# A change to a kernel

A Trainium2 kernel in raw Bass. Each change is traced through the code before it is run; then its result is given, and at the end why.

## The inputs

From the reference program:

~~~python
D_MODEL = 1024
BATCH = 1
SEQ = 512
DEPTH = 1
EPS = 1e-6
N_MOD = 6
CONV_WIDTH = D_MODEL
CONV_KERNEL = 31
MLSTM_HEADS = 4
MLSTM_HEAD_DIM = D_MODEL // MLSTM_HEADS
MLSTM_WIDTH = MLSTM_HEADS * MLSTM_HEAD_DIM
QK_CONV = 4
CHUNK = 64
D_FF = ((8 * D_MODEL + 3 * 256 - 1) // (3 * 256)) * 256
N_GLU = 2 * CONV_WIDTH
N_QK = 2 * MLSTM_WIDTH
N_V = MLSTM_WIDTH
N_O = MLSTM_WIDTH
N_IF = 2 * MLSTM_HEADS
N_MERGE = 2 * D_MODEL
N_IN = N_GLU + N_QK + N_V + N_O + N_IF + N_MERGE
IN_SPLITS = (N_GLU, N_GLU + N_QK, N_GLU + N_QK + N_V, N_GLU + N_QK + N_V + N_O,
             N_GLU + N_QK + N_V + N_O + N_IF)
F_BIAS_OFFSET = N_GLU + N_QK + N_V + N_O + MLSTM_HEADS
PLE_DIM = 256
D_MIX = D_MODEL
RET_HEADS = 4
RET_HEAD_DIM = 128
RET_WIDTH = RET_HEADS * RET_HEAD_DIM
RET_CHUNK = 128
MLA_HEADS = 8
MLA_NOPE_DIM = 64
MLA_ROPE_DIM = 32
MLA_QK_DIM = MLA_NOPE_DIM + MLA_ROPE_DIM
MLA_V_DIM = 64
MLA_WIDTH = MLA_HEADS * MLA_V_DIM
MLA_Q_LORA = 384
MLA_KV_LORA = 256
def setup_inputs(seed=0):
    out = dict(first_inputs(seed))
    for name, value in second_inputs(seed + 1).items():
        if name != "x":
            out[name + "_2"] = value
    return out
def setup_inputs(seed=0):
    import zlib
    import numpy as np
    out = dict(_drawn_inputs(seed))
    spreads = {}
    factors = {'conv_dw_b': 7.233,
     'conv_ln_b': 8.0,
     'b_conv_pw': 8.0,
     'qk_conv_b': 8.0,
     'mlstm_norm_g': 3.301,
     'mla_q_norm_2': 6.58,
     'mla_kv_norm_2': 4.16,
     'ple_norm_2': 3.585,
     'b_ple_gate_2': 8.0,
     'ret_gn_w_2': 8.0}
    for name, (base, spread) in spreads.items():
        noise = np.random.default_rng([zlib.crc32(name.encode()), seed]).standard_normal(out[name].shape)
        drawn = base * np.exp(spread * noise) if base else spread * noise
        out[name] = __import__('jax').numpy.asarray(drawn.astype(out[name].dtype))
    for name, factor in factors.items():
        out[name] = (out[name] * factor).astype(out[name].dtype)
    return out
~~~

## The kernel

This version passes the check below. Parts that the changes do not touch are left out, as marked.

~~~python
from contextlib import ExitStack
import numpy as np
import concourse.bass as bass
from concourse import mybir
ALU = mybir.AluOpType
ACT = mybir.ActivationFunctionType
AX = mybir.AxisListType
F32 = mybir.dt.float32
F32R = mybir.dt.float32r
I32 = mybir.dt.int32
D, S, T = 1024, 512, 4
NF = 2816
# ... lines 13 to 17 left out
VEC = {}
# ... lines 19 to 23 left out
    VEC[_name] = _at
    _at += _n
NVEC = _at
# ... lines 27 to 38 left out
        self.free = [(first + i, ()) for i in range(n)]
    def take(self):
        return self.free.pop(0)
    def give(self, i, *labels):
        self.free.append((i, labels))
class Signals:
    def __init__(self, make, known):
        self.make, self.known = make, known
        self.sems, self.count, self.now = {}, {}, {}
# ... lines 48 to 51 left out
    def up(self, name, *labels, by=1):
        self.count[name] = self.count.get(name, 0) + by
        for label in labels:
            assert label not in self.now, label
            self.now[label] = (name, self.count[name])
        return self.sem(name), by
    def at(self, *label):
        if not self.known:
            return None
        name, value = self.known[label]
        return self.sem(name), value
# ... lines 63 to 65 left out
    def wait_ge(self, *pairs):
        for pair in pairs:
            if pair is None:
                continue
            sem, value = pair
            if self.had.get(sem, 0) < value:
                self.had[sem] = value
                self.e.wait_ge(sem, value)
def plan():
    steps = []
    def add(name, *args):
        steps.append((name, args))
    main, misc, tmp = Ring(0, 4), Ring(4, 4), Ring(0, NT)
# ... lines 79 to 92 left out
    lo_engine = ["dve"]
# ... lines 94 to 102 left out
        lo_engine[0] = eng or was
        while W["cut"] < W["finished"] + W["ahead"] + more:
            split()
        lo_engine[0] = was
# ... lines 107 to 113 left out
    side, spare, later_ops = [], [], []
    rate, due, tick = [0, 0], [0.0], [0]
    def step(n=1):
        for _ in range(n):
# ... lines 118 to 126 left out
        for _ in range(min(n, len(spare))):
            spare.pop(0)()
    def between():
        while later_ops and later_ops[0][0] <= tick[0]:
            later_ops.pop(0)[1]()
        tick[0] += 1
# ... lines 133 to 140 left out
    def gemm(src, tile_no, kt, acts, evac):
        b, free = main.take()
        g = new_tile()
        k0 = 0
        while k0 < kt:
            kn = min(CHUNK, kt - k0)
            n = take(src, tile_no, k0 * 128, kn * 128)
            for ka in range(0, kn, 4):
                kb = min(ka + 4, kn)
                add("hl", b, acts, n, ka * 128, k0 + ka, k0 + kb, free)
# ... lines 151 to 154 left out
            last = k0 + kn == kt
            add("lo", b, acts, n, 0, k0, k0 + kn, last, [("unit", n)] + [("tile", g)] * last)
# ... lines 157 to 164 left out
    def small(src, unit, count, kt, acts, evac):
        st = {}
        def tile(c):
            if c == 0:
                st["n"] = take(src, unit, 0, count * kt * 128)
# ... lines 170 to 172 left out
            add("hl", b, acts, n, c * kt * 128, 0, kt, free)
            if c == count - 1:
                ready(more=1)
            add("lo", b, acts, n, c * kt * 128, 0, kt, True, [("tile", g)] + [("unit", n)] * (c == count - 1))
            if c == count - 1:
                done()
            main.give(b, *evac(unit * count + c, b, g))
            between()
        return [lambda c=c: tile(c) for c in range(count)]
    def gemms(jobs, acts, together=2, hook=None, feed=None):
        group = []
        for src, tile_no, evac, then in jobs[:together]:
            b, free = main.take()
            group.append([b, free, take(src, tile_no, 0, 1024), new_tile(), evac, then])
        for k in range(9):
            if feed:
                feed(k)
            for b, free, n, g, _, _ in group:
                if k < 8:
                    add("hl", b, acts, n, k * 128, k, k + 1, free)
                if k:
                    add("lo", b, acts, n, (k - 1) * 128, k - 1, k, k == 8,
# ... lines 195 to 199 left out
        if hook:
# ... lines 201 to 204 left out
            gemm(src, tile_no, 8, acts, lambda b, g: held.append((b, g)))
            next(parts, None)
            group.append([held[0][0], (), None, held[0][1], evac, then])
        for b, _, _, g, evac, then in group:
# ... lines 209 to 218 left out
    def gemm_tok(src, block, kt, acts, evac):
        banks = [main.take() for _ in range(T)]
        g = new_tile()
        for k0 in range(0, kt, 2):
            n = take(src, block, k0 * 512, 1024)
            for k in range(2):
                last = k0 + k == kt - 1
                add("tok", banks, acts, n, k, k0 + k, last, [("unit", n)] * (k == 1) + [("tile", g)] * last)
# ... lines 227 to 235 left out
    class SumSq:
# ... lines 237 to 239 left out
        def add(self, src, after, scale=None, eng="dve"):
            if self.n == 0:
                add("square", self.name, 0, self.a, self.free, src, after, scale)
                self.t = ("sq", self.name, 0)
            else:
                j, free = tmp.take()
                add("square", self.name, self.n, j, free, src, after, scale)
                add("sum", self.name, self.n, self.a, j, self.t, eng)
                self.t = ("ss", self.name, self.n)
                tmp.give(j, self.t)
            self.n += 1
            return ("sq", self.name, self.n - 1)
        def columns(self):
            b, bfree = misc.take()
            add("columns", self.name, self.a, b, bfree, self.t)
# ... lines 255 to 260 left out
    def spread(name, src, after):
        i, free = tmp.take()
        b, bfree = misc.take()
        add("spread", name, src, i, free, b, bfree, after)
        tmp.give(i, ("rows", name))
        return b
    def root_of(ss, width):
        b = ss.columns()
# ... lines 269 to 271 left out
    def rows_of(ss, width):
        return spread(ss.name, ("small", root_of(ss, width)), [("rs", ss.name)])
# ... lines 274 to 279 left out
    def normed(name, n, b, after):
# ... lines 281 to 284 left out
        def second(i):
            add("normlo", name, i, js[i])
            tmp.give(js[i], ("hi", name, i), ("lo", name, i))
# ... lines 288 to 290 left out
    mod_a, mod_b, mod_c = misc.take(), misc.take(), misc.take()
    for p in range(4):
        add("ada_load", p)
        if p < 2:
            load()
            load()
    csil, gmix = keepc(8), keepc(8)
    add("csil", csil)
    ss = SumSq("x0")
# ... lines 300 to 362 stand in the diff
        if i == 1:
            total["j"], free = tmp.take()
            add("conv_sum", 1, total["j"], 0, 1, free)
            return
        add("conv_sum", i - 1, total["j"], None, i - 1, ())
        add("conv_sum", i, total["j"], None, i, ())
    def glu(i):
        pending = {}
        def keep(b, g):
            pending["v"] = (b, g)
            return None
        def evac(b, g):
# ... lines 375 to 381 stand in the diff
        def product(v, j):
            add("glu_mul", i, v, j)
            if i % 2:
                spare.extend(sums)
                sums.clear()
                if i < 7:
                    sums.append(lambda: conv_sum(i))
                spare.extend([lambda z=z, j=j: add("tap", i - 1 + z, j)
                             for j in range(31) for z in range(2)])
# ... lines 391 to 403 left out
        j, free = tmp.take()
# ... lines 405 to 411 left out
    def decays():
        k1, free = tmp.take()
        fence("decay")
        add("decay_begin", k1, free, mus)
        for t in range(T):
            add("decay", t, k1, mus)
            yield
        tmp.give(k1, ("decay", 3))
        add("decay_rows")
        for _ in range(6):
            yield
        b, free = misc.take()
        add("decay_cols", b, free, cb, gd)
        misc.give(b, ("cb",), ("gd",))
    side.append(decays())
# ... lines 427 to 430 left out
    def qk_tile(h, z, i, toks, after):
        def evac(b, g):
# ... lines 433 to 436 left out
            def silu():
                add("qk_silu", h, z, j, after)
                tmp.give(j, ("qk", h, z))
                toks.append(("qk", h, z))
            later_ops.append((tick[0] + 1, silu))
            return [("xp", h, z)]
        return evac
# ... lines 444 to 449 stand in the diff
        mb, free = misc.take()
        jm, freem = tmp.take()
        add("m_rows", h, mb, free, jm, freem)
        misc.give(mb, ("m_rows", h))
        yield
        off, weigh = 0, None
        for k in range(T):
# ... lines 457 to 465 left out
            yield
# ... lines 467 to 470 left out
        for t in range(T):
# ... lines 472 to 474 left out
            yield
        cols = [scratch(24), scratch(8)] + [scratch(4) for _ in range(5)]
# ... lines 477 to 479 left out
        for _ in range(5):
            yield
# ... lines 482 to 487 left out
    for h in range(4):
# ... lines 489 to 495 left out
        side.append(attend(h, toks))
# ... lines 497 to 504 left out
    for n, (first, i) in enumerate([(32, i) for i in range(6)] + [(48, i) for i in range(6)] +
# ... lines 506 to 510 left out
    fence("gc")
    conv_sum(7)
    def gc_evac(i):
        def evac(b, g):
            add("gc", i, b, g)
            return [("gc", i)]
        return evac
    def layer_norm():
        for _ in range(3):
            yield
        b, free = misc.take()
# ... lines 522 to 530 left out
        for _ in range(7):
            yield
        r = root_of(ss, D)
        yield
        yield
        b = spread("ln", ("small", r), [("rs", "ln")])
        for z in range(8):
            add("ln_out", z, b)
            if z % 3 == 2:
                yield
# ... lines 541 to 548 stand in the diff
        def evac(b, g):
            j, free = tmp.take()
            add("pw", i, b, g, j, free)
# ... lines 552 to 558 stand in the diff
    ss = SumSq("x1")
    def out_evac(i):
        def evac(b, g):
            add("out", i, b, g)
            ss.add(("XT", i), [("x", 1, i)])
            return [("x", 1, i)]
        return evac
    gemms([("w_out", i, out_evac(i), lambda: ada_more(2 if ada_at[0] < 24 else 0)) for i in range(8)], "z", 0)
    gffn, gg = keepc(8), keepc(8)
    add("gains", gffn, gg)
    def ffn_up(which, acts, names, hook=None):
        jobs = []
        def part(i):
# ... lines 572 to 576 left out
            def evac(b, g):
                add("up", which, i, b, g, pend["j"])
                tmp.give(pend["j"], ("hi", f"m{which}", i), ("lo", f"m{which}", i))
# ... lines 580 to 583 left out
        if which == 1:
            jobs = [(*job[:3], lambda: ada_more(1 if ada_at[0] < 32 else 0)) if n % 2 else job
                    for n, job in enumerate(jobs)]
# ... lines 587 to 590 left out
    def rotary():
        j, free = tmp.take()
        k, free2 = tmp.take()
        add("rot_load", j, free)
        yield
        add("rot_pos", j, k, free2)
        fence("rot")
        for z in range(2):
            for m in range(2):
                add("rot_turns", z, m, j, k)
                yield
                add("rot_less", z, m, j)
                yield
            yield
            add("rot_sin", z)
            yield
            add("rot_cos", z, j)
            yield
            add("rot_cos2", z)
            yield
# ... lines 611 to 623 left out
    side.append(rotary())
# ... lines 625 to 629 left out
    def final_rows():
        b1 = ss1.columns()
        b2 = ss2.columns()
# ... lines 633 to 639 left out
        yield
        yield
        b = spread("fin", ("keep", rcol), [("rcol",)])
        add("fin_rows", b)
        misc.give(b, ("rrow", 1))
        yield
        b = spread("x2", ("small", r1), [("rs", "x2")])
        for i in range(8):
# ... lines 648 to 650 left out
            yield
# ... lines 652 to 656 left out
    side.append(final_rows())
# ... lines 658 to 671 left out
        j, free = tmp.take()
# ... lines 673 to 694 left out
    def latent_norm(ss, n, name):
        yield
        r = root_of(ss, 128 * n)
        yield
        yield
        normed(name, n, spread(ss.name, ("small", r), [("rs", ss.name)]), [])
    side.append(latent_norm(ssq, 3, "cq"))
    side.append(latent_norm(sskv, 2, "kv"))
# ... lines 703 to 712 left out
    for u in range(4):
        for product in small("w_uq", u, 2, 3, "cq", q_evac):
            product()
    for product in small("w_uk", 0, 4, 2, "kv", k_evac):
        product()
# ... lines 718 to 726 left out
        b, free = misc.take()
# ... lines 728 to 733 left out
        b, free = misc.take()
# ... lines 735 to 759 left out
        b, free = main.take()
# ... lines 761 to 811 left out
        b, free = misc.take()
# ... lines 813 to 819 left out
            after = ss.add(("bank", b), [("tile", g)], eng="pool" if i < 7 else "dve")
# ... lines 821 to 837 left out
    e_products = [product for u in range(2) for product in small("w_pp", u, 4, 2, "p", e_evac)]
# ... lines 839 to 844 left out
    b = spread("mix", ("small", r), [("rs", "mix")])
# ... lines 846 to 855 left out
    def ffn_rows():
        r = root_of(ss, D)
        yield
        b = spread("x4", ("small", r), [("rs", "x4")])
        add("rrow2", b)
        misc.give(b, ("rrow", 2))
        b = sse.columns()
# ... lines 863 to 873 left out
    def e_rows():
        yield
        b = spread("e", ("keep", ecol), [("ecol",)])
# ... lines 877 to 888 left out
def program(nc, A, out, known):
    steps, units = plan()
    ctx = ExitStack()
    with ctx:
        G = Signals(lambda name: ctx.enter_context(nc.semaphore(name)), known)
        up, at = G.up, G.at
        def each(labels):
            return [at(*label) for label in labels]
# ... lines 897 to 899 left out
        P_ = [ctx.enter_context(nc.psum_tensor(f"bank{i}", [128, 512], F32)) for i in range(8)]
# ... lines 901 to 908 left out
        V_ = place("vecs", o, [128, NVEC]); o += (NVEC * 4 + 31) // 32 * 32
        C_ = place("consts", o, [128, NCONST]); o += (NCONST * 4 + 31) // 32 * 32
        ONES = place("ones", o, [128, 128]); o += 512
        SM = place("small", o, [128, 256]); o += 1024
        KEEP = place("kept", o, [128, 176]); o += 704
        MOD = place("mod", o, [128, 48]); o += 192
# ... lines 915 to 918 left out
        SPH.append(place("sph_first", o, [128, 1024], F32R))
        SPL.append(place("spl_first", o + 4128, [128, 1024], F32R))
# ... lines 921 to 924 left out
        B = o
# ... lines 926 to 937 left out
        ADA = [place(f"ada{i}", B + 17344 + 4096 * i, [128, 2, 512]) for i in range(16)]
# ... lines 939 to 970 left out
        def vec(name, i, p=slice(0, 128)):
            return V_[p, VEC[name] + i:VEC[name] + i + 1]
# ... lines 973 to 976 left out
        def keep(a, n):
            return KEEP[:, a:a + n]
        def token(t):
            return slice(t * 128, (t + 1) * 128)
# ... lines 981 to 986 left out
        def columns_of(src, n):
# ... lines 988 to 992 left out
            if kind == "var":
                return sm(i, 2 * n).rearrange("p (n two) -> p n two", two=2)[:, :, 1]
            return sm(i, n)
        def slot(n):
            return n if n <= NSPL else (n - 1) % NSPL
# ... lines 998 to 1004 stand in the diff
            return SPH[slot(n)][:, 0:units[n][3]]
        def spl(n):
            return SPL[slot(n)][:, 0:units[n][3]]
        lo_of = {n: eng for name, (n, *eng) in ((s, a) for s, a in steps if s == "split") for eng in eng}
        def fenced(name, *engines):
            return [at("fence", name, e) for e in engines or ("PE", "ACT", "DVE", "POOL")]
        block = ctx.enter_context(nc.Block())
        newest = {}
        def follow(engine):
            def up_(name, *labels):
                pair = up(name, *labels)
                newest[engine] = (name, G.count[name])
# ... lines 1017 to 1020 left out
        def run(program_of):
            for name, args in steps:
                if name in program_of:
                    program_of[name](*args)
        @block.sync
        def _(e):
            w = Waited(e, G)
            def begin():
                e.dma_start(C_[:], A["consts"]).then_inc(*up("d_consts", ("consts",), by=16))
                e.dma_start(V_[:], A["vecs"]).then_inc(*up("d_vecs", ("vecs",), by=16))
# ... lines 1031 to 1036 left out
                if n >= NRAW:
                    w.wait_ge(at("wh", n - NRAW), at("wl", n - NRAW))
                e.dma_start(raw(n), A[name][tile, :, first:first + size]).then_inc(
                    *up(f"d_raw{n % NRAW}", ("raw", n), by=16))
            def ada_load(p):
                for z in range(4):
# ... lines 1043 to 1052 stand in the diff
                e.dma_start(VB[:], A["b_v"].broadcast_to([128, 1024])).then_inc(*up("d_vb", ("vb",), by=16))
                e.dma_start(SEL[:], A["sel"]).then_inc(*up("d_sel", ("sel",), by=16))
            def rot_load(j, free):
                w.wait_ge(*each(free))
                e.dma_start(TMP[j][:].bitcast(I32), A["pos"].broadcast_to([128, S])).then_inc(
                    *up("d_pos", ("pos",), by=16))
            def w2_begin():
                w.wait_ge(*fenced("w2"))
# ... lines 1061 to 1065 left out
            def p_load():
                w.wait_ge(*fenced("wo"))
# ... lines 1068 to 1071 left out
            def e_reload():
                w.wait_ge(*fenced("er"), at("e_spilt"))
# ... lines 1074 to 1079 left out
            run({"begin": begin, "load": load, "ada_load": ada_load, "ada_more": ada_more, "v_begin": v_begin, "rot_load": rot_load,
# ... lines 1081 to 1083 left out
        def _(e):
            w = Waited(e, G)
            up, fence = follow("PE")
            def hl(b, acts, n, col, ka, kb, free):
# ... lines 1088 to 1096 left out
            def lo(b, acts, n, col, ka, kb, last, labels):
                low = HALVES[acts][1]
                for k in range(ka, kb):
                    q = slice(col + (k - ka) * 128, col + (k - ka + 1) * 128)
                    w.wait_ge(at("lo", acts, k))
                    m = e.matmul(P_[b][:], sph(n)[:, q], low[:, k, :], start=False, stop=last and k == kb - 1)
                if labels:
                    m.then_inc(*up("s_product", *labels))
            def tok(banks, acts, n, k, kk, last, labels):
                hi, low = HALVES[acts]
                half = slice(k * 512, (k + 1) * 512)
                w.wait_ge(at("wl", n), at("hi", acts, kk), at("lo", acts, kk))
                for t in range(T):
# ... lines 1110 to 1112 left out
                    e.matmul(P_[b][:], hi[:, kk, token(t)], sph(n)[:, half], start=kk == 0, stop=False)
                    e.matmul(P_[b][:], hi[:, kk, token(t)], spl(n)[:, half], start=False, stop=False)
                    m = e.matmul(P_[b][:], low[:, kk, token(t)], sph(n)[:, half], start=False, stop=last)
                if labels:
                    m.then_inc(*up("s_product", *labels))
            def columns(name, a, b, bfree, after):
                w.wait_ge(at(*after), at("ones"), *each(bfree))
                for t in range(T):
                    m = e.matmul(P_[b][:, t:t + 1], TMP[a][:, token(t)], ONES[:, 0:1], start=True, stop=True)
                m.then_inc(*up("s_column", ("cols", name)))
            def spread(name, src, i, free, b, bfree, after):
                w.wait_ge(at("ones"), *each(bfree))
                for t in range(T):
# ... lines 1126 to 1135 stand in the diff
                w.wait_ge(at("ada", 8 * cb + 7), at("ones"), *each(free))
                for i in range(8):
                    m = e.matmul(P_[b][:, i:i + 1], ACC[:, token(i)], ONES[:, 0:1], start=True, stop=True)
                m.then_inc(*up("s_column", ("ada_cols", cb)))
            def decay_cols(b, free, cb, gd):
                w.wait_ge(at("rowc", 9), at("m_true"), at("consts"), *each(free))
# ... lines 1142 to 1144 left out
                for t in range(T):
                    m = e.transpose(bank[:, 40 + 4 * t:44 + 4 * t], IR[:, token(t)], IDENT[0:4, 0:4])
# ... lines 1147 to 1150 left out
            def score(h, k, s, b, free, j, freej, jm, cb):
                wide = (T - k) * 128
                w.wait_ge(*[at("qk", h, z) for z in range(4)], *each(free))
                e.matmul(P_[b][:, 0:wide], QK[:, s, 2, token(k)], QK[:, s, 0, k * 128:512], start=True, stop=False)
                e.matmul(P_[b][:, 0:wide], QK[:, s, 3, token(k)], QK[:, s, 1, k * 128:512], start=False,
# ... lines 1156 to 1162 left out
            def turn(h, d, b, free):
                w.wait_ge(at("htn", h), *each(free))
                for t in range(T):
                    m = e.transpose(P_[b][:, token(t)], HT[:, t, token(d)], IDENT)
# ... lines 1167 to 1170 left out
            def mla_score(h, t, b, free, j, freej, mx, nmx, rsum):
# ... lines 1172 to 1174 left out
                e.matmul(P_[b][:, 0:wide], QH[:, h, token(t)], KH[:, h, 0:wide], start=True, stop=True).then_inc(
                    *up("s_score", ("mla_mm", h, t)))
            def mla_turn(h, t, b, free, j):
                w.wait_ge(at("mla_exp", h, t), *each(free))
                for k in range(t + 1):
                    m = e.transpose(P_[b][:, token(k)], TMP[j][:, token(k)], IDENT)
# ... lines 1181 to 1188 left out
            def ret_score(h, k, off, b, free):
                wide = (T - k) * 128
                w.wait_ge(at("rq", h), at("rk", h), *each(free))
                e.matmul(P_[b][:, 0:wide], RK[:, h % 2, token(k)], RQ[:, h % 2, k * 128:512], start=True,
                         stop=True).then_inc(*up("s_score", ("ret_mm", h, k)))
            def ret_value(h, t, b, free):
                w.wait_ge(at("rs_sc", h, t), at("rv", T - 1), *each(free))
                for k in range(t + 1):
                    c0 = SC_OFF[k] + (t - k) * 128
                    m = e.matmul(P_[b][:, token(t)], SC2[:, c0:c0 + 128], RV[:, k, token(h)], start=k == 0,
                                 stop=k == t)
                m.then_inc(*up("s_value", ("ret_v", h, t)))
            def rg(i, b, g, j, free, b2, free2):
                w.wait_ge(at("ry", i), *each(free2))
                for t in range(T):
                    m = e.transpose(P_[b2][:, token(t)], RY[:, t, token(i)], IDENT)
                m.then_inc(*up("s_turned", ("ry_tr", i)))
            def mix_mla(i, b, free):
                w.wait_ge(at("mo", 2 * i + 1), *each(free))
# ... lines 1208 to 1214 stand in the diff
                 "mix_mla": mix_mla, "fence": fence})
        @block.scalar
        def _(e):
            w = Waited(e, G)
            up, fence = follow("ACT")
            def split(n, eng):
# ... lines 1221 to 1224 left out
            def csil(a):
                w.wait_ge(at("vecs"))
                e.activation(keep(a, 8), V_[:, VEC["c"]:VEC["c"] + 8], ACT.Silu).then_inc(*up("s_ada_a", ("csil",)))
# ... lines 1228 to 1238 left out
            def gates(b, g, j, free, k, free2):
                p = slice(32, 36)
                z, y = TMP[j], TMP[k]
                w.wait_ge(at("tile", g), *fenced("v"))
# ... lines 1243 to 1263 left out
            def qk_silu(h, z, j, after):
                w.wait_ge(at("qk_conv", h, z, 3), *fenced("qk"), *each(after))
# ... lines 1266 to 1269 left out
            def score(h, k, s, b, free, j, freej, jm, cb):
                w.wait_ge(at("dm", h, k), at("m_rows", h), at("cb"), *each(freej))
                for t in range(k, T):
                    n = sum(T - i for i in range(k)) + t - k
                    src = TMP[j][:, 0:128] if t == k else TMP[jm][:, token(t)]
                    e.activation(TMP[j][:, token(t - k)], src, ACT.Exp, bias=KEEP[:, cb + 4 * n + h:cb + 4 * n + h + 1],
# ... lines 1276 to 1281 left out
            def turn(h, d, b, free):
                w.wait_ge(at("hm_tr", h, d), *fenced("qk"))
# ... lines 1284 to 1289 left out
            def gc(i, b, g):
                w.wait_ge(at("tile", g), *fenced("gc"))
                e.activation(GC[:, i, :], P_[b][:], ACT.Sigmoid, bias=vec("b_mg", i)).then_inc(
                    *up("s_gate", ("gc", i)))
# ... lines 1294 to 1296 left out
            def ln_out(z, b):
# ... lines 1298 to 1300 left out
                w.wait_ge(at("ln_act", z), *fenced("gc"))
                e.activation(AH[:, z, :], CO[:, z, :], ACT.Copy).then_inc(*up("s_cut_a", ("hi", "a", z)))
            def pw(i, b, g, j, free):
                w.wait_ge(at("merged_in", i), *fenced("pw"))
                e.activation(HH[:, i, :], TMP[j][:], ACT.Copy).then_inc(*up("s_cut_a", ("hi", "z", i)))
            def norm(name, i, j, free, b, after):
                w.wait_ge(at("norm", name, i))
                if name in ("n1", "n2"):
                    shift = MOD[:, SHIFT[name] + i:SHIFT[name] + i + 1]
                    if name == "n2":
                        w.wait_ge(*fenced("f1"), at("modb", 1))
# ... lines 1312 to 1327 left out
            def up_(which, i, b, g, j):
                w.wait_ge(at("up_done", which, i))
                w.wait_ge(*fenced(f"f{which}"))
                e.activation(MH[:, i, :], TMP[j][:], ACT.Copy).then_inc(*up("s_cut_a", ("hi", f"m{which}", i)))
            def rot_sin(z):
                sn = TRIG[:, 2 * z + 1, :]
                w.wait_ge(at("rot_clip", z), *fenced("rot"))
# ... lines 1335 to 1340 left out
            def down1(i, b, g, gg):
                w.wait_ge(at("x", 2, i), at("gg"), *fenced("d1"))
                e.activation(HH[:, i, :], XT[:, i, :], ACT.Copy, scale=keep(gg + i, 1)).then_inc(
                    *up("s_cut_a", ("hi", "n3", i)))
            def rv(t, b, g, rcol):
                w.wait_ge(at("tile", g), at("rcol"), *fenced("w2"))
                e.activation(RV[:, t, :], P_[b][:], ACT.Copy, scale=keep(rcol + t, 1)).then_inc(
                    *up("s_rv", ("rv", t)))
            def q_copy(i, b, g):
                w.wait_ge(at("tile", g), *fenced("q"))
                e.activation(QH[0:64, i, :], P_[b][0:64, :], ACT.Copy).then_inc(*up("s_qkv", ("q_copy", i)))
            def k_copy(i, b, g):
                w.wait_ge(at("tile", g), *fenced("w2"))
# ... lines 1354 to 1361 left out
            def mla_score(h, t, b, free, j, freej, mx, nmx, rsum):
# ... lines 1363 to 1365 left out
                e.activation(TMP[j][:, 0:wide], P_[b][:, 0:wide], ACT.Exp, bias=sm(nmx, 1), scale=SCALE,
                             accum_out=KEEP[:, a:a + 1]).then_inc(*up("s_weight", ("mla_exp", h, t)))
# ... lines 1368 to 1378 left out
            def mix_ret():
                for h in range(4):
                    w.wait_ge(at("rg", h), *fenced("mix"))
# ... lines 1382 to 1389 left out
            def emb(i, b, g):
                w.wait_ge(at("tile", g), *fenced("wo"))
                e.activation(EE[:, i, :], P_[b][:], ACT.Copy).then_inc(*up("s_qkv", ("e", i)))
            def pf_hi(i):
                w.wait_ge(at("x", 4, i), *fenced("e"))
# ... lines 1395 to 1403 left out
            run({"split": split, "csil": csil, "square": square, "rsqrt": rsqrt, "glu": glu, "gates": gates, "decay_cols": decay_cols, "qk": qk,
                 "qk_silu": qk_silu, "m_rows": m_rows, "score": score, "vals": vals, "turn": turn,
                 "gate_mul": gate_mul, "gc": gc, "ln_mean": ln_mean, "ln_out": ln_out, "pw": pw, "norm": norm,
# ... lines 1407 to 1411 left out
        def _(e):
# ... lines 1413 to 1429 left out
            def spread(name, src, i, free, b, bfree, after):
                r = columns_of(src, T)
                w.wait_ge(*each(after), *each(free), at("consts"))
                for t in range(T):
                    e.tensor_scalar(TMP[i][:, token(t)], IDENT, r[:, t:t + 1], None, ALU.mult).then_inc(
                        *up("s_scale", ("diag", name, t)))
            def mod_sum(p, first, last, acc):
                wide = TMP[acc[0]][:]
                for k in range(first, last):
                    x, s = ADA[4 * p + k // 2][:, k % 2, :], KEEP[:, k:k + 1]
                    w.wait_ge(at("ada_w", p, k // 2))
                    if k == 0:
                        w.wait_ge(at("csil"), *each(acc[1]))
                        ins = e.tensor_scalar(wide, x, s, None, ALU.mult)
                    else:
# ... lines 1445 to 1458 stand in the diff
                                       ALU.mult).then_inc(*up("s_ada", ("gmix", p)))
            def ada(u):
                k, s = u % 8, KEEP[:, u % 8:u % 8 + 1]
                w.wait_ge(at("more", u))
                if k == 0:
# ... lines 1464 to 1470 stand in the diff
                    ins = e.scalar_tensor_tensor(ACC[:], MORE[more(u)][:], s, ACC[:], ALU.mult, ALU.add)
                ins.then_inc(*up("s_ada", ("ada", u)))
            def ada_columns(cb, b, free):
                part = slice(16 + 8 * cb, 24 + 8 * cb)
                w.wait_ge(at("ada_cols", cb), at("vecs"))
                e.tensor_tensor(MOD[:, part], P_[b][:, 0:8], V_[:, VEC["b_ada"] + 16 + 8 * cb:VEC["b_ada"] + 24 + 8 * cb],
                                ALU.add).then_inc(*up("s_ada", ("modb", cb)))
# ... lines 1478 to 1481 left out
            def tap(i, j):
                src = CP[:, i, j:j + 512]
                wt = V_[:, VEC["dw_w"] + i * 31 + j:VEC["dw_w"] + i * 31 + j + 1]
                if j == 0:
                    w.wait_ge(at("conv_in", i), at("zpad", 0), at("mod_cols", 3))
# ... lines 1487 to 1501 left out
            def v(blk, t, b, g):
                half = slice(blk * 512, (blk + 1) * 512)
                w.wait_ge(at("tile", g), at("vb"), *fenced("v"))
# ... lines 1505 to 1507 left out
            def gates(b, g, j, free, k, free2):
                p = slice(32, 36)
                w.wait_ge(at("gate", 4), *fenced("v"))
                e.scalar_tensor_tensor(LF[:], TMP[j][p, :], 0.0, TMP[k][p, :], ALU.min, ALU.subtract).then_inc(
                    *up("s_decay", ("lf",)))
            def decay(t, k1, mus):
                q, last = token(t), slice((t + 1) * 128 - 1, (t + 1) * 128)
                m0, m1 = KEEP[0:4, mus + t:mus + t + 1], KEEP[0:4, mus + t + 1:mus + t + 2]
# ... lines 1516 to 1526 left out
                e.tensor_tensor(m1, MROW[:, last], BR[:, last], ALU.add).then_inc(*up("s_decay", ("decay", t)))
            def decay_rows():
                n = 0
                for k in range(T):
                    for t in range(k, T):
                        if t == k:
                            w.wait_ge(at("decay", 3))
                            ins = e.tensor_copy(ROWC[:, n, :], CR[:, token(k)])
# ... lines 1535 to 1544 left out
            def qk(h, z, i, s, b, g, j, free, xp_free):
                for k in range(1, 4):
                    wt = V_[:, VEC["qk_w"] + 4 * i + k:VEC["qk_w"] + 4 * i + k + 1]
# ... lines 1548 to 1550 left out
            def score(h, k, s, b, free, j, freej, jm, cb):
                w.wait_ge(at("m_rows", h), at("consts"), *each(freej))
                e.tensor_tensor(TMP[j][:, 0:128], TMP[jm][:, token(k)], MBIG, ALU.add).then_inc(
# ... lines 1554 to 1561 left out
            def head_norm(h, cols, gd):
# ... lines 1563 to 1569 left out
                var = sm(ag, 8).rearrange("p (t two) -> p t two", two=2)[:, :, 1]
# ... lines 1571 to 1600 left out
            def pw(i, b, g, j, free):
                w.wait_ge(at("tile", g), at("gc", i), *each(free))
                e.scalar_tensor_tensor(TMP[j][:], P_[b][:], vec("b_pw", i), GC[:, i, :], ALU.add, ALU.mult).then_inc(
                    *up("s_merge", ("pw", i)))
                w.wait_ge(at("pw", i), at("hm", 2, i))
                e.tensor_tensor(TMP[j][:], TMP[j][:], HM[:, i, :], ALU.add).then_inc(*up("s_merge", ("merged_in", i)))
                w.wait_ge(at("hi", "z", i), *fenced("pw"))
                e.tensor_tensor(HL[:, i, :], TMP[j][:], HH[:, i, :].bitcast(F32), ALU.subtract).then_inc(
                    *up("s_cut", ("lo", "z", i)))
            def out_(i, b, g):
                w.wait_ge(at("tile", g), at("x", 0, i), at("modb", 0))
                e.scalar_tensor_tensor(XT[:, i, :], P_[b][:], MOD[:, 16 + i:17 + i], XT[:, i, :], ALU.mult,
                                       ALU.add).then_inc(*up("s_x", ("x", 1, i)))
            def gains(gffn, gg):
                w.wait_ge(at("modb", 2), at("vecs"))
                e.scalar_tensor_tensor(keep(gffn, 8), MOD[:, 32:40], 1.0, V_[:, VEC["g_ffn"]:VEC["g_ffn"] + 8],
                                       ALU.add, ALU.mult).then_inc(*up("s_scale", ("gffn",)))
                e.tensor_tensor(keep(gg, 8), V_[:, VEC["g_fin"]:VEC["g_fin"] + 8],
                                V_[:, VEC["g_pre"]:VEC["g_pre"] + 8], ALU.mult).then_inc(*up("s_scale", ("gg",)))
            def norm(name, i, j, free, b, after):
                if name == "n1":
                    x, col = XT[:, i, :], KEEP[:, GMIX + i:GMIX + i + 1]
                    w.wait_ge(at("rows", "x0"), at("x", 0, i), at("gmix", i // 2))
                elif name == "n2":
                    x, col = XT[:, i, :], KEEP[:, GFFN + i:GFFN + i + 1]
                    w.wait_ge(at("rows", "x1"), at("x", 1, i), *each(after))
                elif name == "cq":
# ... lines 1628 to 1635 left out
            def normlo(name, i, j):
# ... lines 1637 to 1640 left out
                if name in ("n1", "n2"):
                    shift = MOD[:, SHIFT[name] + i:SHIFT[name] + i + 1]
                    if name == "n2":
                        w.wait_ge(*fenced("f1"), at("modb", 1))
# ... lines 1645 to 1648 left out
                ins.then_inc(*up("s_cut", ("lo", name, i)))
# ... lines 1650 to 1669 left out
            def rot_turns(z, m, j, k):
                ang, kk = TRIG[:, 2 * z, :], TMP[j][:]
                by = (2048.0, 1.0)[m]
                if m == 0:
                    w.wait_ge(at("rot_pos"), at("consts"), *fenced("rot"))
# ... lines 1675 to 1713 left out
            def down1_lo(i, gg):
                w.wait_ge(at("hi", "n3", i), *fenced("d1"))
                e.scalar_tensor_tensor(HL[:, i, :], XT[:, i, :], keep(gg + i, 1), HH[:, i, :].bitcast(F32), ALU.mult,
                                       ALU.subtract).then_inc(*up("s_cut", ("lo", "n3", i)))
# ... lines 1718 to 1731 left out
            def fin_x(i, b):
                w.wait_ge(at("rows", "x2"), at("x", 2, i), at("lo", "n3", i), at("ss", "x2", 7), at("ss", "x2g", 7))
                e.scalar_tensor_tensor(XT[:, i, :], XT[:, i, :], vec("g_fin", i), P_[b][:], ALU.mult,
                                       ALU.mult).then_inc(*up("s_x", ("x", 3, i)))
            def latent(name, i, b, g):
                w.wait_ge(at("tile", g), at("rrow", 1), *fenced("w2"))
                e.tensor_tensor(TILES[name][:, i, :], P_[b][:], RROW[:], ALU.mult).then_inc(
                    *up("s_latent", ("latent", name, i)))
            def rope_rows(name, dst, b, after, j, free, k, free2):
                to = KR[64:96, :] if dst[0] == "KR" else QH[64:96, dst[1], :]
                w.wait_ge(*each(after), at("sin", 1), at("cos", 1), *each(free), *each(free2))
                w.wait_ge(*fenced("w2" if dst[0] == "KR" else "q"))
# ... lines 1744 to 1763 left out
            def k_rope():
                w.wait_ge(at("kr"), *fenced("w2"))
                for h in range(1, 8, 2):
                    e.tensor_copy(KH[64:96, h, :], KR[64:96, :]).then_inc(*up("s_qkv_d", ("kh_rope", h)))
            def mla_score(h, t, b, free, j, freej, mx, nmx, rsum):
                wide = (t + 1) * 128
                w.wait_ge(at("mla_mm", h, t))
                e.tensor_tensor(P_[b][:, token(t)], P_[b][:, token(t)], MNEG, ALU.add).then_inc(
# ... lines 1772 to 1792 left out
            def ret_stats(h, b, stats, aggs):
                w.wait_ge(at("ret_v", h, 3))
                for t in range(T):
                    e.bn_stats(sm(stats + 6 * t, 6), P_[b][:, token(t)]).then_inc(*up("s_head_d", ("ret_st", h, t)))
# ... lines 1797 to 1825 left out
            def branch(name, i, b, after):
                w.wait_ge(at(*after), *fenced("wo" if name == "MIXO" else "d2"))
# ... lines 1828 to 1836 left out
            def pf_lo(i):
                w.wait_ge(at("hi", "n4", i))
                e.scalar_tensor_tensor(HL[:, i, :], XT[:, i, :], vec("g_pf", i), HH[:, i, :].bitcast(F32), ALU.mult,
                                       ALU.subtract).then_inc(*up("s_cut", ("lo", "n4", i)))
# ... lines 1841 to 1856 left out
            def pg(i, b, g, j, free):
                w.wait_ge(at("pg_gate", i), at("es", i))
                e.tensor_tensor(TMP[j][:], TMP[j][:], EE[:, i, :], ALU.mult).then_inc(*up("s_x", ("pg_mul", i)))
                w.wait_ge(at("pg_mul", i), at("x", 5, i), at("lo", "x2", i))
                e.tensor_tensor(XT[:, i, :], XT[:, i, :], TMP[j][:], ALU.add).then_inc(*up("s_x", ("x", 6, i)))
            run({"split": split, "sum": total, "rsqrt": rsqrt, "spread": spread,
                 "mod_sum": mod_sum, "mod_tiles": mod_tiles, "ada": ada, "ada_columns": ada_columns, "glu_mul": glu_mul, "tap": tap, "conv_sum": conv_sum, "v": v, "gates": gates, "decay": decay,
# ... lines 1864 to 1876 left out
        def _(e):
            w = Waited(e, G)
            up, fence = follow("POOL")
            def begin():
                e.memset(ONES[:], 1.0).then_inc(*up("s_set", ("ones",)))
# ... lines 1882 to 1892 left out
            def v_begin():
                w.wait_ge(*fenced("v"))
                e.memset(VT[:, :, :, 256:257], 1.0).then_inc(*up("s_set", ("v_ones",)))
            def decay_begin(k1, free, mus):
                w.wait_ge(*each(free))
                e.memset(TMP[k1][0:4, 0:128], 1.0).then_inc(*up("s_set", ("one_row",)))
                w.wait_ge(*fenced("decay"))
                e.memset(KEEP[0:4, mus:mus + 1], 0.0).then_inc(*up("s_set", ("mu0",)))
# ... lines 1901 to 1916 left out
            def rope_full(name, h, b, g, j, free, k, free2):
                to = (RQ if name == "rq" else RK)[:, h % 2, :]
                w.wait_ge(at("turned", name, h, 2), *fenced("w2"))
# ... lines 1920 to 1940 left out
def _several(w, c):
    t = _tiles(w)
    n, _, k = t.shape
# ... lines 1944 to 1950 left out
def layout(x):
# ... lines 1952 to 1957 left out
    ada = x["w_ada"][0].reshape(8, 128, 6, 1024)
# ... lines 1959 to 2040 left out
~~~

## The check

Each version is built for the chip and then run in the instruction-level simulator with its race detector on. The run must end, and the outputs must be finite and agree with the reference within bounds. A version can fail by a data race, a semaphore race, a deadlock, NaN or inf, wrong values, a read of memory that it has not written, or a refusal by the build. The simulator fills memory that was never written with NaN and refuses most reads of bytes that still belong to an earlier tile.

## Change 1, to the kernel above

~~~diff
--- before.py
+++ after.py
@@ -300,63 +300,55 @@
     for i in range(8):
         ss.add(("XT", i), [("x", 0, i)])
     b0 = rows_of(ss, D)
-    turn_free = [mod_a[1], mod_c[1]]
     accs = {}
     def mod_sum(p, first, last):
         if first == 0:
             accs[p] = tmp.take()
+            add("mod_far", p, mod_a[0], mod_a[1])
         add("mod_sum", p, first, last, accs[p])
-        if last == 8:
-            add("mod_cols", p, accs[p][0], (mod_a[0], mod_c[0])[p % 2], turn_free[p % 2])
-            tmp.give(accs[p][0], ("mod_cols", p))
     def mod_pair(p):
-        add("mod_tiles", p, (mod_a[0], mod_c[0])[p % 2])
-        turn_free[p % 2] = [("mod", p)]
+        add("mod_cols", p, accs[p][0], mod_c[0], mod_c[1])
+        tmp.give(accs[p][0], ("mod_cols", p))
+        add("mod_tiles", p, mod_a[0], mod_c[0])
         js = [tmp.take() for _ in range(2)]
         for z in range(2):
             add("norm", "n1", 2 * p + z, *js[z], b0, [])
         for z in range(2):
             add("normlo", "n1", 2 * p + z, js[z][0])
             tmp.give(js[z][0], ("hi", "n1", 2 * p + z), ("lo", "n1", 2 * p + z))
-    mod_sum(0, 0, 8)
-    lo_engine[0] = "pool"
+    mod_sum(0, 0, 6)
     split()
     split()
-    lo_engine[0] = "dve"
-    mod_sum(1, 0, 4)
     mod_pair(0)
+    mod_sum(1, 0, 3)
     def mod_feed(k):
         p = k // 2
         if k % 2 == 0 and p < 3:
-            mod_sum(p + 1, 4, 8)
+            mod_sum(p + 1, 3, 6)
             if p < 2:
-                mod_sum(p + 2, 0, 4)
+                mod_sum(p + 2, 0, 3)
         if k % 2 and p < 3:
             mod_pair(p + 1)
         if k == 6:
             W["ahead"] = NSPL - 1
             misc.give(b0, ("norm", "n1", 7))
-            misc.give(mod_a[0], *turn_free[0])
-            misc.give(mod_c[0], *turn_free[1])
+            misc.give(mod_a[0], ("mod", 3))
+            misc.give(mod_c[0], ("mod", 3))
             misc.give(mod_b[0], *mod_b[1])
     def ada_more(count):
         for u in ada_left:
-            if u + 6 < 24:
-                add("ada_more", u + 6)
-            elif u in (22, 23):
-                add("ada_more", u + 2)
-            elif 24 <= u < 30:
-                add("ada_more", u + 2)
-        ada_left.clear()
-        for _ in range(count):
-            u = ada_at[0]
-            ada_at[0] += 1
-            add("ada", u)
-            ada_left.append(u)
             if u % 8 == 7:
                 b, free = misc.take()
                 add("ada_columns", u // 8, b, free)
                 misc.give(b, ("modb", u // 8))
+            nxt = u + 2 if u < 6 or 22 <= u < 30 else u + 6 if 8 <= u < 18 else None
+            if nxt:
+                add("ada_more", nxt)
+        ada_left.clear()
+        for _ in range(count):
+            add("ada", ada_at[0])
+            ada_left.append(ada_at[0])
+            ada_at[0] += 1
     ada_at, ada_left = [0], []
     total = {}
     def conv_sum(i):
@@ -375,7 +367,10 @@
             j, free = tmp.take()
             v, gv = pending["v"]
             add("glu", i, b, g, j, free)
-            later_ops.append((tick[0] + 1, lambda: product(v, j)))
+            if i < 7:
+                later_ops.append((tick[0] + 1, lambda: product(v, j)))
+            else:
+                product(v, j)
             tmp.give(j, ("conv_in", i))
             main.give(v, ("conv_in", i))
             return [("glu_gate", i)]
@@ -444,6 +439,7 @@
     def attend(h, toks):
         while len(toks) < 4:
             yield
+        yield
         yield
         yield
         s = (h + 1) % 2
@@ -541,8 +537,11 @@
         misc.give(b, ("ln_mul", 7))
     rate[:] = [1, 0]
     side.append(layer_norm())
+    add("ada_more", 0)
+    add("ada_more", 1)
     for i in range(8):
         gemm("w_in", 40 + i, 8, "n1", gc_evac(i))
+        ada_more(1)
     flush()
     fence("pw")
     def pw_evac(i):
@@ -552,7 +551,7 @@
             tmp.give(j, ("hi", "z", i), ("lo", "z", i))
             return [("pw", i)]
         return evac
-    for u in range(6):
+    for u in range(8, 14):
         add("ada_more", u)
     gemms([("w_pw", i, pw_evac(i), lambda: ada_more(1)) for i in range(8)], "a")
     rate[:] = [0, 0]
@@ -998,7 +997,7 @@
         def slot_before(n):
             return n - NSPL - (n <= 2 * NSPL)
         def more(u):
-            return (u + 4) % 6 if u < 24 else u % 2
+            return (u - 6) % 6 if 8 <= u < 24 else u % 2
         def raw(n):
             return RAW[n % NRAW][:, 0:units[n][3]]
         def sph(n):
@@ -1043,10 +1042,12 @@
                     e.dma_start(ADA[4 * p + z][:], A["w_ada1"][p, z]).then_inc(
                         *up(f"d_ada{p}{z}", ("ada_w", p, z), by=16))
             def ada_more(u):
-                if u < 6:
+                if u < 2:
+                    w.wait_ge(*fenced("gc"))
+                elif 8 <= u < 12:
                     w.wait_ge(*fenced("pw"))
                 else:
-                    w.wait_ge(at("ada", u - 6 if u < 24 else u - 2))
+                    w.wait_ge(at("ada", u - 6 if 8 <= u < 26 else u - 2))
                 e.dma_start(MORE[more(u)][:], A["w_ada2"][u]).then_inc(*up(f"d_more{more(u)}", ("more", u), by=16))
             def v_begin():
                 w.wait_ge(*fenced("v"))
@@ -1126,10 +1127,18 @@
                     w.wait_ge(at("diag", name, t))
                     m = e.matmul(P_[b][:, token(t)], ONES[:], TMP[i][:, token(t)], start=True, stop=True)
                 m.then_inc(*up("s_rows", ("rows", name)))
+            def columns_of_pair(p):
+                return [2 * p + z % 2 + 8 * (z // 2) for z in range(4)]
+            def mod_far(p, b, free):
+                w.wait_ge(at("csil"), at("ada_w", p, 3), *each(free))
+                for z, et in enumerate(columns_of_pair(p)):
+                    for k in range(2):
+                        m = e.matmul(P_[b][:, et:et + 1], ADA[4 * p + 3][:, k, token(z)], KEEP[:, 6 + k:7 + k],
+                                     start=k == 0, stop=k == 1)
+                m.then_inc(*up("s_column", ("mod_far", p)))
             def mod_cols(p, acc, b, free):
-                w.wait_ge(at("mod_near", p, 7), at("ones"), *each(free))
-                for z in range(4):
-                    et = 2 * p + z % 2 + 8 * (z // 2)
+                w.wait_ge(at("mod_near", p, 5), at("ones"), *each(free))
+                for z, et in enumerate(columns_of_pair(p)):
                     m = e.matmul(P_[b][:, et:et + 1], TMP[acc][:, token(z)], ONES[:, 0:1], start=True, stop=True)
                 m.then_inc(*up("s_column", ("mod_cols", p)))
             def ada_columns(cb, b, free):
@@ -1208,7 +1217,7 @@
                 for t in range(T):
                     m = e.transpose(P_[b][:, token(t)], MO[:, t, token(i)], IDENT)
                 m.then_inc(*up("s_turned", ("mo_tr", i)))
-            run({"hl": hl, "lo": lo, "tok": tok, "columns": columns, "spread": spread, "mod_cols": mod_cols,
+            run({"hl": hl, "lo": lo, "tok": tok, "columns": columns, "spread": spread, "mod_far": mod_far, "mod_cols": mod_cols,
                  "ada_columns": ada_columns, "decay_cols": decay_cols, "m_rows": m_rows, "score": score,
                  "vals": vals, "turn": turn, "ln_mean": ln_mean, "mla_score": mla_score, "mla_turn": mla_turn,
                  "mla_value": mla_value, "ret_score": ret_score, "ret_value": ret_value, "rg": rg,
@@ -1445,14 +1454,16 @@
                         w.wait_ge(at("mod_near", p, k - 1))
                         ins = e.scalar_tensor_tensor(wide, x, s, wide, ALU.mult, ALU.add)
                     ins.then_inc(*up("s_ada", ("mod_near", p, k)))
-            def mod_tiles(p, b):
+            def mod_tiles(p, far, near):
                 p2 = slice(2 * p, 2 * p + 2)
                 def two(x, first):
                     return x[:, first:first + 16].rearrange("p (a b) -> p a b", a=2)[:, :, p2]
                 g8 = GMIX + 2 * p
-                w.wait_ge(at("mod_cols", p), at("vecs"))
-                e.tensor_tensor(two(MOD, 0), two(P_[b], 0), two(V_, VEC["b_ada"]), ALU.add).then_inc(
-                    *up("s_ada", ("mod", p)))
+                w.wait_ge(at("mod_far", p), at("vecs"))
+                e.tensor_tensor(two(MOD, 0), two(P_[far], 0), two(V_, VEC["b_ada"]), ALU.add).then_inc(
+                    *up("s_ada", ("mod_half", p)))
+                w.wait_ge(at("mod_half", p), at("mod_cols", p))
+                e.tensor_tensor(two(MOD, 0), two(MOD, 0), two(P_[near], 0), ALU.add).then_inc(*up("s_ada", ("mod", p)))
                 w.wait_ge(at("mod", p))
                 e.scalar_tensor_tensor(KEEP[:, g8:g8 + 2], MOD[:, 8 + 2 * p:10 + 2 * p], 1.0,
                                        V_[:, VEC["g_mix"] + 2 * p:VEC["g_mix"] + 2 * p + 2], ALU.add,
@@ -1464,7 +1475,7 @@
                     if u:
                         w.wait_ge(at("ada_cols", u // 8 - 1))
                     else:
-                        w.wait_ge(*fenced("pw"))
+                        w.wait_ge(*fenced("gc"))
                     ins = e.tensor_scalar(ACC[:], MORE[more(u)][:], s, None, ALU.mult)
                 else:
                     w.wait_ge(at("ada", u - 1))
~~~

### Trace

1. The diff, hunk by hunk.
- Plan 300: the k range is split. DVE sums k 0 to 5 into a TMP slot, and PE does k 6 and 7 through `mod_far` into bank `mod_a`. `mod_cols` always writes `mod_c`, and `turn_free` is removed. The two first splits move off "pool". In `ada_more`, `ada_columns` is deferred by one call and there is a new `nxt` rule.
- 375: for i = 7, `product` is called at once.
- 444: one more `yield`.
- 541: loads 0 and 1, and `ada_more(1)` after each gc gemm.
- 552: loads 8 to 13 replace loads 0 to 5.
- 998: a new `more(u)` slot map.
- 1043: new waits for the MORE loads.
- 1126 and 1208: PE `mod_far`, and `mod_cols` waits on `mod_near` 5.
- 1445: `mod_tiles` reads two banks and has a new label `mod_half`.
- 1464: `ada(0)` waits on fence "gc".

2. Banks. `misc = Ring(4, 4)`, so `mod_a`, `mod_b`, `mod_c` are banks 4, 5, 6 and `b0` is bank 7. The frees of `mod_a`, `mod_b` and `mod_c` are the initial `()`, so `each(free)` in `mod_far` and `mod_cols` waits on nothing for every p. Before the change, `turn_free[p % 2] = [("mod", p)]` made `mod_cols(p+2)` wait for the DVE read of the same bank, and consecutive pairs alternated between banks 4 and 6. That wait is gone.

3. Step order: mod_far 0, mod_sum(0,0,6), split, split, mod_cols 0, mod_tiles 0, norms, mod_far 1, mod_sum(1,0,3). The feed then adds:
- k=0: mod_sum(1,3,6), mod_far 2, mod_sum(2,0,3).
- k=1: mod_cols 1, mod_tiles 1.
- k=2: mod_sum(2,3,6), mod_far 3, mod_sum(3,0,3).
- k=3: pair 2; k=4: mod_sum(3,3,6); k=5: pair 3.

The PE queue is therefore far 0, cols 0, far 1, far 2, hl k=0, cols 1, and so on. The DVE queue is sum 0, splits, tiles 0, norms, sum 1, sum 2 in part, tiles 1.

4. Does the PE write of bank 4 in `mod_far(1)` stay apart from the DVE read of bank 4 in `mod_tiles(0)`? `mod_far` waits on `at("csil"), at("ada_w", p, 3), *each(free)`: an ACT signal, a DMA signal and nothing from DVE. The PE instruction before it, `mod_cols(0)`, waits on `("mod_near", 0, 5)`, which DVE raises before `mod_tiles(0)`. The DVE read `two(P_[far], 0)` waits only on `at("mod_far", p), at("vecs")` with p = 0. No semaphore orders the read against far 1 or far 2 in either direction.

5. Columns. `columns_of_pair(0)` is [0, 1, 8, 9], p=1 gives [2, 3, 10, 11], p=2 gives [4, 5, 12, 13]. `two(P_[far], 0)` for p=0 reads columns 0, 1, 8, 9. The bytes are disjoint, but both sides cover all 128 partitions of bank 4. The Trainium skill, "PSUM — Partial Sum Buffer", states that two engines on one bank and quadrant collide even at disjoint columns, and that guarding goes by bank, not by address. This pair is an unordered bank conflict.

6. Is overlap only theoretical? After `mod_near(0,5)`, PE runs four one-column matmuls into bank 6 and then eight into bank 4 once `ada_w(1,3)` has landed. DVE runs two splits and then reads bank 4. Far 1 and far 2 fall in that same window, depending on DMA arrival. The same gap recurs: far 3 follows cols 1 and hl k=1 on PE, and hl k=1 waits on the high half of n1 tile 1, produced before `mod_tiles(1)`. Nothing printed orders far 3 against the read in `mod_tiles(1)`.

7. Bank 6. `mod_cols(1)` waits on `("mod_near", 1, 5)`, raised by a DVE instruction later than `mod_tiles(0)`. Between them DVE executes `w.wait_ge(at("mod", p))`, so the read of bank 6 has completed. `mod_cols(2)` waits on `mod_near(2,5)`, issued at k=2 after `mod_tiles(1)` at k=1. That chain closes bank 6, and p=3 follows the same pattern.

8. Accumulation in `mod_far`. Each column runs `start=k == 0` and then `stop=k == 1` back to back, so no two groups are open at once. The next start clears bits and leaves the data in place. The sum over k 6 and 7 of `ADA[4p+3][:, k, token(z)]` transposed times `KEEP[:, 6+k]` matches `ADA[4 * p + k // 2][:, k % 2, :]` at k = 6, 7. Operands are [128,128] and [128,1] in SBUF, in fp32 if `place` defaults to it; its definition is left out. The values add up: far plus bias, plus near.

9. `mod_tiles`. Each `tensor_tensor` takes one PSUM input, which is legal. The second waits on `mod_half` and `mod_cols`. Both banks return with `("mod", 3)`, which follows both reads.

10. ADA reuse. `tap` at j=0 waits on `("mod_cols", 3)`. PE runs far 3 before cols 3, and matmuls complete in order, so the new PE reads of ADA are covered wherever that wait guards the region.

11. Loads of MORE. The loads are:
- 0 and 1 directly; u 0 to 5 give 2 to 7.
- 8 to 13 directly; u 8 to 17 give 14 to 23.
- u 22 to 29 give 24 to 31.

All 32 are loaded once. Slots: u below 8 use `u % 2` and wait on `ada(u-2)`. Units 8 to 11 use slots 2 to 5 behind fence "pw". Unit 12 uses slot 0 and waits on `ada(6)`; unit 13 uses slot 1 and waits on `ada(7)`. Unit 14 uses slot 2 and waits on `ada(8)`. Units 18 and 19 use slots 0 and 1 after 12 and 13. Unit 24 uses slot 0 and waits on `ada(18)`, the last user; 25 waits on `ada(19)`; 26 waits on `ada(24)`. Every slot reuse has its wait.

12. New lifetimes. Slots 0 and 1 and ACC are now live from fence "gc", formerly from later points. Their placement relative to buffers used during the gc phase is in lines left out. Deferred `ada_columns(0)` is added at the first pw call, before `ada(8)`, which waits on `ada_cols 0`, so no cycle forms. `modb` 1 arrives after `ada(15)` in the first out call, and `ada(23)` is reached after four out calls, with the fifth adding `modb` 2 before `gains`. Whether a call follows `ada(31)` depends on the omitted ffn jobs.

13. The direct `product(v, j)` at i = 7 adds `glu_mul` right after `glu`, before the gives with `("conv_in", i)`; its waits are left out. The extra `yield` only delays steps.

14. Ranking. The earliest fault is at the start of the program: PE writes bank 4 in `mod_far(1)` and `mod_far(2)` with no ordering against the DVE read of bank 4 in `mod_tiles(0)`, after the removal of the `turn_free` wait. The lack of ordering holds on every schedule. The columns are disjoint, so the finding rests on conflict by bank, not by byte. The omitted placements of step 12 come later. The expected first failure is a PSUM bank conflict reported as a data race.

Verdict before the run: it fails with a data race (chance of passing: 30 in 100).

### Result

The version failed with a data race.

~~~text
PsumBankConflict: PSUM bank conflict (core 0): PE WRITE(bank4) and the earlier DVE READ(bank4) both use PSUM bank 4, partitions 0-31, and nothing orders them: the earlier instruction is DVE instruction #22 and engine PE is only synchronized with DVE instructions through #19.
Prior Instruction I-10812 : DVE TensorTensor wait:S[d_vecs]>=16 out=[dt.float32@mod_68_set:[[48, 128], [8, 2], [1, 2]]] in=[dt.float32@bank4_set:[[512, 128], [8, 2], [1, 2]], dt.float32@vecs_63_set+8:[[562, 128], [8, 2], [1, 2]]] op=AluOpType.add  update:S[s_ada]++1
Current Instruction I-1106 :  PE Matmult wait:S[d_ada13]>=16 out=[dt.float32@bank4_set+2:[[512, 128], [1, 1]]] in=[dt.float32@kept_67_set+6:[[176, 128], [1, 1]], dt.float32@ada7_107_set:[[1024, 128], [1, 128]]] start_tensor_calc=True stop_tensor_calc=False tile_size=(128, 128) tile_position=(0, 0) 
~~~

## Trying a fix

Steps 4 and 5 found this fault. The PE Matmult waiting on `d_ada13` writes bank4 column 2 from `ada7`: `mod_far(1)`. DVE instruction #22 is the bank4 read in `mod_tiles(0)`; PE is synchronized only through #19. Step 6's later pairs need ordering too.

~~~diff
--- before.py
+++ after.py
@@ -305,10 +305,11 @@
         if first == 0:
             accs[p] = tmp.take()
-            add("mod_far", p, mod_a[0], mod_a[1])
+            b, free = (mod_a, mod_b)[p % 2]
+            add("mod_far", p, b, [("mod_half", p - 2)] if p > 1 else free)
         add("mod_sum", p, first, last, accs[p])
     def mod_pair(p):
         add("mod_cols", p, accs[p][0], mod_c[0], mod_c[1])
         tmp.give(accs[p][0], ("mod_cols", p))
-        add("mod_tiles", p, mod_a[0], mod_c[0])
+        add("mod_tiles", p, (mod_a, mod_b)[p % 2][0], mod_c[0])
         js = [tmp.take() for _ in range(2)]
         for z in range(2):
@@ -335,5 +336,5 @@
             misc.give(mod_a[0], ("mod", 3))
             misc.give(mod_c[0], ("mod", 3))
-            misc.give(mod_b[0], *mod_b[1])
+            misc.give(mod_b[0], ("mod", 3))
     def ada_more(count):
         for u in ada_left:
~~~

Far sums alternate between banks 4 and 5, the latter reserved but idle in the printed plan. Far 2 and far 3 wait for `mod_half` 0 and 1, both earlier in step order, so no cycle appears. Bank 5 now returns with `("mod", 3)`. The count of banks is unchanged. The remaining risk is a hidden second fault: the placements of `MORE` and `ACC` behind fence "gc" and some readers of reused ADA bytes are left out. Chance of passing: 77 in 100.

The patched version passed the check.

The run confirms the repair in the simulator; the patched version was not run on a chip. The patch cures the fault: neighbouring pairs use different banks, and `mod_far(2)` and `mod_far(3)` wait for the read two pairs back. In exchange, those two now wait for DVE, and bank 5 returns only with `("mod", 3)`. The split of k stays. No run tested the change's other hunks alone.

## Why change 1 failed

The rule that decides the case comes from the Trainium skill, "PSUM — Partial Sum Buffer": two engines may not use one bank and quadrant at once, even at disjoint columns.

In the kernel before the change, `turn_free[p % 2] = [("mod", p)]` guarded such reuse; the change removed it, and the ring's initial `()` that replaced it waits on nothing.

A chip would be harmed whenever the two accesses overlap in time (not run). By that page the run ends with status 1004 and colliding reads mostly return wrong data.

The trace in hindsight. Steps 4 and 5 decided it. One clause of step 11 is false: it has every load below 8 wait on `ada(u-2)`, but loads 0 and 1 wait on fence "gc" (`if u < 2: w.wait_ge(*fenced("gc"))`); only loads 2 to 7 wait on `ada(u-2)`. This slip has no bearing on the failure.

The result settles the doubt of step 14: the check goes by bank, not byte. The gap that step 6 names for far 2 is the same fault; the one for far 3 is of the same kind, but whether it was open depends on left-out waits of `hl`, and the run reported only far 1. The patched version orders all of them by alternating two banks and by a wait on `("mod_half", p - 2)`.

Steps 8, 12 and 13 rested on left-out lines, and step 10 on unseen placement. Step 6's claim about the waits of hl k=1 also leaned on omitted lines. The patched version keeps the MORE, ACC and `product` lines unchanged and passed, so the simulator accepts them there.

To carry over. When a change has one engine write a PSUM bank again that another engine reads between the writes, check that each write is ordered after the previous read of that bank. A wait on that read's label does it, and so does a wait on a later label that the reading engine raises only after the read has completed, as `mod_near` does for bank 6 in step 7. A ring's initial empty free list waits on nothing, and disjoint columns give no protection.
